# A change to a kernel

A Trainium2 kernel in raw Bass. Each change is traced through the code before it is run; then its result is given, and at the end why.

## The inputs

From the reference program:

~~~python
D_MODEL = 1024
BATCH = 1
SEQ = 2048
DEPTH = 2
DEC_BATCH = 8
DEC_SEQ = 4
PAST_LEN = 2048
PAGE_SIZE = 128
N_A_LAYERS = DEPTH // 2
N_B_LAYERS = DEPTH - N_A_LAYERS
GLA_HEADS = 4
GLA_DK = D_MODEL // 2
GLA_DV = D_MODEL
GLA_DK_HEAD = GLA_DK // GLA_HEADS
GLA_DV_HEAD = GLA_DV // GLA_HEADS
GLA_GATE_RANK = 16
GLA_TAU = 16.0
GLA_CHUNK = 64
SB_HEADS = 16
SB_HEAD_DIM = D_MODEL // SB_HEADS
SB_WIDTH = SB_HEADS * SB_HEAD_DIM
SB_BIAS_INIT = -7.0
Q_BLOCK = 128
RMS_EPS = 1e-6
kernel_name = "yoco_gla_stickbreaking_step"
_drawn_inputs = setup_inputs
def setup_inputs(seed: int = 0) -> dict:
    key = jax.random.key(seed)
    ks = jax.random.split(key, 20)
    n_pages = PAST_LEN // PAGE_SIZE
    n_used = DEC_BATCH * n_pages
    n_phys = n_used + n_used // 4
    a_in = 2 * GLA_DK + 2 * GLA_DV + GLA_GATE_RANK
    nrm = jax.random.normal
    f32 = jnp.float32
    page_table = jax.random.permutation(ks[5], n_phys)[:n_used].reshape(DEC_BATCH, n_pages).astype(jnp.int32)
    return {
        "x_prompt": nrm(ks[0], (BATCH, SEQ, D_MODEL), f32),
        "x_sample": nrm(ks[1], (DEC_BATCH, DEC_SEQ, D_MODEL), f32),
        "state_gla": nrm(ks[2], (N_A_LAYERS, DEC_BATCH, GLA_HEADS, GLA_DK_HEAD, GLA_DV_HEAD), f32),
        "cache_k": nrm(ks[3], (n_phys, PAGE_SIZE, SB_HEADS, SB_HEAD_DIM), f32),
        "cache_v": nrm(ks[4], (n_phys, PAGE_SIZE, SB_HEADS, SB_HEAD_DIM), f32),
        "page_table": page_table,
        "g_norm_a": 1.0 + 0.05 * nrm(ks[6], (N_A_LAYERS, D_MODEL), f32),
        "w_in_a": nrm(ks[7], (N_A_LAYERS, D_MODEL, a_in), f32) * D_MODEL ** -0.5,
        "w_alpha2": nrm(ks[8], (N_A_LAYERS, GLA_GATE_RANK, GLA_DK), f32) * GLA_GATE_RANK ** -0.5,
        "b_alpha": 0.1 * nrm(ks[9], (N_A_LAYERS, GLA_DK), f32),
        "g_head_a": 1.0 + 0.05 * nrm(ks[10], (N_A_LAYERS, GLA_DV_HEAD), f32),
        "w_out_a": nrm(ks[11], (N_A_LAYERS, GLA_DV, D_MODEL), f32) * GLA_DV ** -0.5,
        "g_kv": 1.0 + 0.05 * nrm(ks[12], (D_MODEL,), f32),
        "w_kv": nrm(ks[13], (D_MODEL, 2 * SB_WIDTH), f32) * D_MODEL ** -0.5,
        "g_norm_b": 1.0 + 0.05 * nrm(ks[14], (N_B_LAYERS, D_MODEL), f32),
        "w_in_b": nrm(ks[15], (N_B_LAYERS, D_MODEL, 2 * SB_WIDTH), f32) * D_MODEL ** -0.5,
        "b_sb": SB_BIAS_INIT + 0.5 * nrm(ks[18], (N_B_LAYERS, SB_HEADS), f32),
        "w_out_b": nrm(ks[16], (N_B_LAYERS, SB_WIDTH, D_MODEL), f32) * SB_WIDTH ** -0.5,
        "g_final": 1.0 + 0.05 * nrm(ks[17], (D_MODEL,), f32),
    }
def setup_inputs(seed=0):
    import zlib
    import numpy as np
    out = dict(_drawn_inputs(seed))
    spreads = {}
    factors = {'cache_k': 2.708, 'g_norm_b': 8.0, 'b_sb': 7.609}
    for name, (base, spread) in spreads.items():
        noise = np.random.default_rng([zlib.crc32(name.encode()), seed]).standard_normal(out[name].shape)
        drawn = base * np.exp(spread * noise) if base else spread * noise
        out[name] = __import__('jax').numpy.asarray(drawn.astype(out[name].dtype))
    for name, factor in factors.items():
        out[name] = (out[name] * factor).astype(out[name].dtype)
    return out
~~~

## The kernel

This version passes the check below. Parts that the changes do not touch are left out, as marked.

~~~python
import math
from contextlib import ExitStack
import numpy as np
import concourse.bass as bass
from concourse import mybir
ALU = mybir.AluOpType
ACT = mybir.ActivationFunctionType
F32 = mybir.dt.float32
F32R = mybir.dt.float32r
BF16 = mybir.dt.bfloat16
I32 = mybir.dt.int32
ds = bass.ds
P = 128
D = 1024
KD = D // P
SEQ = 2048
NSEQ, TSEQ = 8, 4
SMP = NSEQ * TSEQ
TOK = SEQ + SMP
SPAN = 416
# ... lines 21 to 23 left out
GH, DK, DV = 4, 128, 256
RANK = 16
CHUNK = 64
NCK = SEQ // CHUNK
TAU = 16.0
NH, HD = 16, 64
# ... lines 30 to 33 left out
def over_tiles(engine, step, skip_first=False):
# ... lines 35 to 47 left out
class Scope:
# ... lines 49 to 54 left out
    def sb(self, name, shape, dt=F32):
        return self.stack.enter_context(self.nc.sbuf_tensor(f"{self.prefix}_{name}", shape, dt))
    def ps(self, name, shape, dt=F32):
        return self.stack.enter_context(self.nc.psum_tensor(f"{self.prefix}_{name}", shape, dt))
    def sem(self, name):
        sem = self.nc.alloc_semaphore(f"{self.prefix}_{name}")
        self.used.append(sem)
        return sem
    def sems(self, name, n):
        return [self.sem(f"{name}{i}") for i in range(n)]
# ... lines 65 to 80 left out
def normalise_project(nc, c, name, x_tile, job, tail):
    w_in, g, blocks, first_gate, gate_gain, dst = job
    with ExitStack() as stack:
        s = Scope(nc, stack, name)
        x_hi, x_lo = (s.sb(n, [P, KD, TOK], F32R) for n in ("x_hi", "x_lo"))
# ... lines 86 to 95 left out
        spans = [(q * SPAN, SPAN) for q in range(TOK // SPAN)]
        n_spans = len(spans)
# ... lines 98 to 100 left out
        h_in, w_in_sem, stored = s.sems("h_in", h_ring), s.sems("w_in", 2), s.sems("stored", 2)
        gain_in = s.sem("gain_in")
        eps_set, sumsq_made, root_made, rstd_made, xn_made, turned, x_hi_made, x_lo_made, w_scaled_made, w_hi_made, \
            w_lo_made, chunk_done, copied, gate_made = (s.sem(n) for n in (
# ... lines 105 to 143 left out
        def _(act):
            def parts(t):
# ... lines 146 to 166 left out
            def evict(n, i, b, width, gate, follows_gate):
                for q, (at, size) in enumerate(spans):
# ... lines 169 to 171 left out
                    act.activation(out[:, b, at:at + size], acc[:, q, 0:size],
                                   ACT.Sigmoid if gate else ACT.Copy).then_inc(copied, 1)
# ... lines 174 to 176 left out
        def _(dve):
            def multiply_gate(n, b):
                for q, (at, size) in enumerate(spans):
                    dve.wait_ge(copied, n * n_spans + (q + 1))
# ... lines 181 to 183 left out
            def split_weights(n, i, b, width, gate, follows_gate):
                dve.wait_ge(w_in_sem[b], 16 * i + 16)
                if from_tile(n, 1):
                    dve.wait_ge(w_lo_made, n)
# ... lines 188 to 191 left out
                if from_tile(n, 2):
                    dve.wait_ge(chunk_done, (n - 1) * n_spans)
                dve.tensor_copy(w_hi[:, b, :, 0:width], w_scaled[:, :, 0:width]).then_inc(w_hi_made, 1)
                dve.wait_ge(w_hi_made, n + 1)
                dve.tensor_tensor(w_lo[:, b, :, 0:width], w_scaled[:, :, 0:width],
                                  w_hi[:, b, :, 0:width].bitcast(F32), ALU.subtract).then_inc(w_lo_made, 1)
                if follows_gate:
                    multiply_gate(n - 1, 1 - b)
            def parts(t):
                n = rows_of(t)
                for u in (2 * t, 2 * t + 1):
                    dve.wait_ge(x_hi_made, u + 1)
                    dve.tensor_tensor(x_lo[:, part(u), t * P:t * P + n],
                                      turned_ps[:, u % turn_ring, :].rearrange("p (k n) -> p k n", n=P)[:, :, 0:n],
                                      x_hi[:, part(u), t * P:t * P + n].bitcast(F32),
                                      ALU.subtract).then_inc(x_lo_made, 1)
# ... lines 208 to 223 left out
        def _(pe):
            def products(b, q):
                at, size = spans[q]
                for k in range(KD):
                    for w, x in ((w_hi, x_hi), (w_lo, x_hi), (w_hi, x_lo)):
                        mm = pe.matmul(acc[:, q, 0:size], w[:, b, k, :], x[:, k, at:at + size],
                                       start=(k == 0 and w is w_hi and x is x_hi),
                                       stop=(k == KD - 1 and x is x_lo))
                mm.then_inc(chunk_done, 1)
            for t in range(n_tiles):
                n, b = rows_of(t), t % 2
                pe.wait_ge(xn_made, t + 1)
                for u in (2 * t, 2 * t + 1):
                    if u >= turn_ring:
                        pe.wait_ge(x_lo_made, u - turn_ring + 1)
                    for j in range(half):
                        k = (u % 2) * half + j
                        mm = pe.transpose(turned_ps[:, u % turn_ring, j * P:j * P + n], xn[0:n, b, k * P:(k + 1) * P],
                                          c.ident[0:n, 0:n])
                    mm.then_inc(turned, 1)
                for q in range(n_spans):
                    if tiles_of(q) == t:
                        pe.wait_ge(w_lo_made, 1)
                        pe.wait_ge(x_lo_made, 2 * t)
                        products(0, q)
            pe.wait_ge(x_lo_made, 2 * n_tiles)
            products(0, n_spans - 1)
            def step(n, i, b, width, gate, follows_gate):
                pe.wait_ge(w_lo_made, n + 1)
                for q in range(n_spans):
                    if follows_gate:
                        pe.wait_ge(gate_made, (n - first_gate - 1) * n_spans + (q + 1))
                    else:
                        pe.wait_ge(copied, (n - 1) * n_spans + (q + 1))
                    products(b, q)
            over_blocks(pe, step)
        @block.gpsimd
        def _(pool):
            def store(n, i, b, width, gate, follows_gate):
                if gate:
                    pool.wait_ge(gate_made, (n - first_gate) * n_spans + n_spans)
                else:
                    pool.wait_ge(copied, n * n_spans + n_spans)
                pool.wait_ge(gain_in, 32)
                pool.dma_start(dst[ds(n * P, width), :], out[0:width, b, :]).then_inc(stored[b], 16)
            store(0, 0, 0, P, False, False)
# ... lines 270 to 279 stand in the diff
        w_hi, w_lo = (s.sb(n, [P, 2, KD, P], F32R) for n in ("w_hi", "w_lo"))
# ... lines 281 to 287 stand in the diff
                               "chunk_done", "copied", "gate_made", "high_made", "low_made"))
# ... lines 289 to 305 stand in the diff
                    step(j, jb + 1, done + 1, done // 2, 1, (kind, no + 1), (kind, no))
                    with engine.Fori(1, count // 2) as i:
                        for b in range(2):
# ... lines 309 to 315 stand in the diff
                sp.dma_start(gain[:, j, :], g.rearrange("(k p) -> p k", p=P), allow_slow_non_contiguous=True).then_inc(gain_in, 16)
            def step(j, jb, n, i, b, this, last):
                if from_tile(n, 2):
# ... lines 319 to 335 stand in the diff
                    act.wait_ge(chunk_done, n * n_spans + (q + 1))
                    if q == 0 and from_tile(n, 2):
                        act.wait_ge(stored[b], 16 * i)
                    act.activation(out[:, b, at:at + size], acc[:, q, 0:size],
                                   ACT.Sigmoid if kind == "gate" else ACT.Copy).then_inc(copied, 1)
                    if kind == "parts":
                        if q == 0 and from_tile(no, 1):
                            act.wait_ge(parts_stored, no * 32)
                        act.activation(high(at, size), acc[:, q, 0:size], ACT.Copy).then_inc(high_made, 1)
            over_blocks(act, step)
        @block.vector
        def _(dve):
            dve.wait_ge(gain_in, 16 * len(jobs))
            def finish(n, b, kind, no):
                for q, (at, size) in enumerate(spans):
                    if kind == "gate":
                        dve.wait_ge(copied, n * n_spans + (q + 1))
                        dve.tensor_tensor(out[:, b, at:at + size], out[:, b, at:at + size], acc[:, q, 0:size],
                                          ALU.mult).then_inc(gate_made, 1)
                    elif kind == "parts":
                        dve.wait_ge(high_made, no * n_spans + (q + 1))
                        dve.tensor_tensor(low(at, size), acc[:, q, 0:size], high(at, size).bitcast(F32),
                                          ALU.subtract).then_inc(low_made, 1)
            def step(j, jb, n, i, b, this, last):
                dve.wait_ge(w_in[b], 16 * i + 16)
                if from_tile(n, 1):
                    dve.wait_ge(w_lo_made, n)
                dve.tensor_tensor(w_scaled[:, :, :], w_raw[:, b, :, :],
                                  gain[:, j, :].unsqueeze(2).broadcast_to([P, KD, P]),
                                  ALU.mult).then_inc(w_scaled_made, 1)
                dve.wait_ge(w_scaled_made, n + 1)
                if from_tile(n, 2):
                    dve.wait_ge(chunk_done, (n - 1) * n_spans)
                dve.tensor_copy(w_hi[:, b, :, :], w_scaled[:, :, :]).then_inc(w_hi_made, 1)
                dve.wait_ge(w_hi_made, n + 1)
# ... lines 371 to 381 stand in the diff
        def _(pe):
            def products(b, k, q):
                at, size = spans[q]
                for w, x in ((w_hi, x_hi), (w_lo, x_hi), (w_hi, x_lo)):
                    mm = pe.matmul(acc[:, q, 0:size], w[:, b, k, :], x[:, k, at:at + size],
                                   start=(k == 0 and w is w_hi and x is x_hi), stop=(k == KD - 1 and x is x_lo))
                return mm
# ... lines 389 to 400 stand in the diff
                    if last_kind == "gate":
                        pe.wait_ge(gate_made, last_no * n_spans + (q + 1))
                    else:
                        pe.wait_ge(copied, (n - 1) * n_spans + (q + 1))
                    if last_kind == "parts":
                        pe.wait_ge(low_made, last_no * n_spans + (q + 1))
                    for k in range(KD):
                        mm = products(b, k, q)
                    mm.then_inc(chunk_done, 1)
            over_blocks(pe, step)
        @block.gpsimd
        def _(pool):
            def step(j, jb, n, i, b, this, last):
                kind, no = this
                if kind == "gate":
                    pool.wait_ge(gate_made, no * n_spans + n_spans)
                else:
                    pool.wait_ge(copied, n * n_spans + n_spans)
                pool.wait_ge(gain_in, 16 * len(jobs))
                _, _, _, dst, row = jobs[j]
                pool.dma_start(dst[ds(jb * P + row, P), :], out[:, b, :]).then_inc(stored[b], 16)
                if kind == "parts":
                    pool.wait_ge(low_made, no * n_spans + n_spans)
                    pool.dma_start(parts[0][ds(no * P, P), :], high(0, SEQ).bitcast(F32)).then_inc(parts_stored, 16)
                    pool.dma_start(parts[1][ds(no * P, P), :], low(0, SEQ).bitcast(F32)).then_inc(parts_stored, 16)
            over_blocks(pool, step)
            pool.wait_ge(stored[0], 16 * (n_blocks // 2))
            pool.wait_ge(stored[1], 16 * (n_blocks // 2))
            pool.wait_ge(parts_stored, 32 * n_parts)
def gla(nc, c, projT, w_alpha2, b_alpha, state_in, state_prompt, state_sample, o_out, sums, early):
    q_rows, k_rows, v_rows, g_rows, r_rows = 0, GH * DK, 2 * GH * DK, 2 * GH * DK + GH * DV, 2 * GH * DK + 2 * GH * DV
    wide = BANK + SMP
    n_tiles = NT + 1
    with ExitStack() as stack:
        s = Scope(nc, stack, "gla")
        qT, kT, ktT = (s.sb(n, [P, NCH, wide]) for n in ("qT", "kT", "ktT"))
        vgT = s.sb("vgT", [P, NCH, 4, wide])
        rT = s.sb("rT", [RANK, TOK])
        logit, work = (s.sb(n, [P, NCH, wide]) for n in ("logit", "work"))
        b_sum, gap = (s.sb(n, [P, 2, wide]) for n in ("b_sum", "gap"))
        keep = s.sb("keep", [P, wide])
        w2, bias = s.sb("w2", [RANK, DK]), s.sb("bias", [P, 1])
        decay = s.sb("decay", [P, NCH, BANK // CHUNK])
        decay_smp = s.sb("decay_smp", [P, NSEQ])
        vg, vg_smp = s.sb("vg", [P, NCH, 4, 2 * DV]), s.sb("vg_smp", [SMP, 2 * DV])
        o, o_smp = s.sb("o", [P, NCH, 4, DV]), s.sb("o_smp", [SMP, DV])
        square = s.sb("square", [P, DV])
        ke = s.sb("ke", [P, 2, P])
        pT = s.sb("pT", [P, 2, P])
        S = s.sb("S", [P, 8, DV])
        s_in, s_new = s.sb("s_in", [P, NSEQ, DV]), s.sb("s_new", [P, NSEQ, DV])
        ke_smp, pT_smp = s.sb("ke_smp", [SMP, NSEQ, P]), s.sb("pT_smp", [SMP, SMP])
        q_smp = s.sb("q_smp", [P, NSEQ, SMP])
        tok_mask = s.sb("tok_mask", [P, NSEQ, SMP])
        row_mask = s.sb("row_mask", [SMP, NSEQ])
        may, may_smp = s.sb("may", [P, P], I32), s.sb("may_smp", [SMP, SMP], I32)
        mask_work, smp_work = s.sb("mask_work", [P, P]), s.sb("smp_work", [SMP, NSEQ, TSEQ])
        sumsq, sumsq_out = s.sb("sumsq", [P, n_tiles]), s.sb("sumsq_out", [P, n_tiles])
        log_scale = s.sb("log_scale", [P, 1])
        kp_ps, o_ps, ds_ps = (s.ps(n, [P, 2, BANK]) for n in ("kp", "o_acc", "ds"))
        tok_ps = s.ps("tok", [P, BANK])
        logit_ps = s.ps("logit_acc", [P, BANK])
        ld = {n: s.sem(f"in_{n}") for n in ("w2", "b", "s0")}
        in_q, in_k, in_v, in_g = (s.sems(f"in_{n}", NCH) for n in "qkvg")
        once, rest_in = s.sem("once_in"), s.sem("rest_in")
        masks, prep, logit_mm, logit_cp, abs_made, soft_exp, soft_log, log_sigmoid, summed, q_factor, decayed, \
            k_factor, gap_made, gap_factor, keyed, tok_t, tok_cp, kp_t, ke_cp, pt_cp, ds_mm, s_made, o_mm, smp_made, \
# ... lines 468 to 473 left out
        o_stored = s.sems("o_stored", NCH)
# ... lines 475 to 481 left out
        for t in range(NT):
# ... lines 483 to 485 left out
            order += [("gate", 0, t // 4 - 1)] if t % 4 == 1 and t > 4 else []
# ... lines 487 to 491 left out
        order += [("sample", 0), ("turn", 1, 1), ("gate", 0, NCH - 1), ("within", 1, 0)]
# ... lines 493 to 517 left out
        def _(sp):
            def span(h, u):
                at, n = u * BANK, span_size(u)
                sp.dma_start(qT[:, u, 0:n], projT[ds(h * DK + q_rows, DK), at:at + n]).then_inc(in_q[u], 16)
                sp.dma_start(kT[:, u, 0:n], projT[ds(h * DK + k_rows, DK), at:at + n]).then_inc(in_k[u], 16)
                for j, row, sem in ((2, g_rows, in_g[u]), (0, v_rows, in_v[u])):
                    sp.dma_start(vgT[:, u, j:j + 2, 0:n],
                                 projT[ds(h * DV + row, DV), at:at + n].rearrange("(b p) n -> p b n", p=P)
                                 ).then_inc(sem, 16)
# ... lines 527 to 532 left out
            def store_o(h, u):
                sp.wait_ge(gated, h * NCH + (u + 1 + FOUR))
                sp.dma_start(o_out[u * BANK:(u + 1) * BANK, :].rearrange("(t p) n -> p t n", p=P)
                             [:, :, ds(h * DV, DV)], o[:, u, :, :]).then_inc(o_stored[u], 16)
# ... lines 537 to 576 left out
        def _(pe):
            for stored in o_stored + [state_stored, smp_stored, o_smp_stored, sums_stored]:
                pe.sem_inc(stored, ONE)
            def run(h, items):
                def to_tokens(off, t):
# ... lines 582 to 587 left out
                    for j in range(4):
                        mm = pe.transpose(tok_ps[0:n, j * P:(j + 1) * P], vgT[:, u, j, at:at + n], c.ident[:, :])
# ... lines 590 to 618 left out
                def across(t):
                    u, at = place(t)
                    for half in range(2):
# ... lines 622 to 626 left out
                        mm = pe.matmul(o_ps[r, t % 2, 0:DV], qT[:, u, at + half * CHUNK:at + (half + 1) * CHUNK],
# ... lines 628 to 736 left out
        def _(dve):
# ... lines 738 to 743 left out
            def run(h, items):
# ... lines 745 to 788 left out
                for kind, off, *x in items:
# ... lines 790 to 797 left out
                    elif kind == "masks":
                        dve.wait_ge(masks, 16)
                        dve.tensor_copy(may[:, :], mask_work[:, :]).then_inc(prep, 1)
                        dve.tensor_copy(may_smp[:, :], smp_work[:, :, :].rearrange("p s n -> p (s n)")).then_inc(prep, 1)
# ... lines 802 to 835 left out
        def _(pool):
# ... lines 837 to 840 left out
            pool.memset(mask_work[:, :], 1.0).then_inc(masks, 1)
            pool.memset(may[:, :], 0).then_inc(masks, 1)
            pool.memset(smp_work[:, :, :], 1.0).then_inc(masks, 1)
# ... lines 844 to 846 left out
            pool.affine_select(out=keep[:, BANK:], in_=keep[:, BANK:], compare_op=ALU.not_equal, fill=0.0, base=0,
                               pattern=[[0, NSEQ], [1, TSEQ]], channel_multiplier=0).then_inc(masks, 1)
            pool.affine_select(out=tok_mask[:, :, :], in_=tok_mask[:, :, :], compare_op=ALU.is_ge, fill=0.0,
                               base=0, pattern=[[-TSEQ, NSEQ], [1, SMP]], channel_multiplier=0).then_inc(masks, 1)
            pool.affine_select(out=row_mask[:, :], in_=row_mask[:, :], compare_op=ALU.is_ge, fill=0.0,
                               base=0, pattern=[[-TSEQ, NSEQ]], channel_multiplier=1).then_inc(masks, 1)
            pool.affine_select(out=mask_work[:, :], in_=mask_work[:, :], compare_op=ALU.is_ge, fill=0.0,
                               base=0, pattern=[[1, P]], channel_multiplier=-1).then_inc(masks, 1)
            pool.affine_select(out=smp_work[:, :, :], in_=smp_work[:, :, :], compare_op=ALU.is_ge, fill=0.0,
                               base=0, pattern=[[-TSEQ, NSEQ], [0, TSEQ]], channel_multiplier=1).then_inc(masks, 1)
            pool.wait_ge(masks, 12)
            pool.affine_select(out=smp_work[:, :, :], in_=smp_work[:, :, :], compare_op=ALU.is_ge, fill=0.0,
                               base=0, pattern=[[TSEQ, NSEQ], [1, TSEQ]], channel_multiplier=-1).then_inc(masks, 1)
            pool.affine_select(out=tok_mask[:, :, :], in_=tok_mask[:, :, :], compare_op=ALU.is_gt, fill=0.0,
                               base=TSEQ, pattern=[[TSEQ, NSEQ], [-1, SMP]], channel_multiplier=0).then_inc(masks, 1)
            pool.affine_select(out=row_mask[:, :], in_=row_mask[:, :], compare_op=ALU.is_gt, fill=0.0,
                               base=TSEQ, pattern=[[TSEQ, NSEQ]], channel_multiplier=-1).then_inc(masks, 1)
            pool.memset(mask_work[0:CHUNK, CHUNK:], 0.0).then_inc(masks, 1)
            def run(h, items):
                def gate(u):
                    pool.wait_ge(o_cp, h * n_tiles + end_of(u))
                    if u == NCH - 1:
                        pool.tensor_tensor(o_smp[:, :], o_smp[:, :], vg_smp[:, DV:], ALU.mult)
                    pool.tensor_tensor(o[:, u, :, :], o[:, u, :, :], vg[:, u, :, DV:], ALU.mult).then_inc(gated, 1)
                for kind, off, *x in items:
                    if kind == "gate":
                        gate(*x)
                    elif kind == "exp_q":
# ... lines 875 to 877 left out
                        if u == NCH - 1:
                            pieces = [(BANK, NSEQ, TSEQ)] + pieces
                        for lo, m, size in pieces:
                            v = b_sum[:, u % 2, lo:lo + m * size].rearrange("p (c l) -> p c l", l=size)
                            last = pool.tensor_tensor(gap[:, u % 2, lo:lo + m * size].rearrange("p (c l) -> p c l", l=size),
                                                      v[:, :, size - 1:size].broadcast_to([P, m, size]), v, ALU.subtract)
                        last.then_inc(gap_made, 1)
                    elif kind in ("exp_k", "keys"):
# ... lines 886 to 889 left out
                            pool.wait_ge(q_factor, span_no)
                            pool.tensor_tensor(qT[:, u, 0:n], qT[:, u, 0:n], work[:, u, 0:n], ALU.mult).then_inc(keyed, 1)
                            pool.wait_ge(in_k[u], loads)
                            pool.wait_ge(k_factor, span_no)
                            pool.tensor_tensor(ktT[:, u, 0:n], kT[:, u, 0:n], logit[:, u, 0:n], ALU.mult).then_inc(keyed, 1)
                        else:
                            pool.wait_ge(gap_factor, span_no)
# ... lines 897 to 908 stand in the diff
def out_project(nc, c, name, o_in, sums, early, residual, h_out, xnT):
    with ExitStack() as stack:
        s = Scope(nc, stack, name)
        w_late = s.sb("w_late", [P, KD - early.count, D])
        w_hi, w_lo = (s.sb(n, [P, KD, D], F32R) for n in ("w_hi", "w_lo"))
        o = s.sb("o", [P, 2, D])
        oT_hi, oT_lo = (s.sb(n, [P, 2, KD, P], F32R) for n in ("oT_hi", "oT_lo"))
        res, h, xn = (s.sb(n, [P, 2, D]) for n in ("res", "h", "xn"))
        square = s.sb("square", [P, D])
# ... lines 918 to 921 left out
        oT_ps, y_ps, t_ps = s.ps("oT", [P, KD * P]), s.ps("y", [P, 2, D]), s.ps("t", [P, KD * P])
        w_in, o_in_sem, res_in = s.sems("w_in", KD - early.count), s.sems("o_in", 2), s.sems("res_in", 2)
        h_stored, x_stored = s.sems("h_stored", 2), s.sems("x_stored", 2)
        sums_in, root_o_made, rstd_o_made, o_scaled, eps_set, w_hi_made, w_lo_made, o_turned, hi_made, lo_made, y_made, h_made, sumsq_made, root_made, \
            rstd_made, xn_made, x_turned, x_copied = (s.sem(n) for n in (
                "sums_in", "root_o_made", "rstd_o_made", "o_scaled", "eps_set", "w_hi_made", "w_lo_made", "o_turned", "hi_made", "lo_made", "y_made", "h_made",
                "sumsq_made", "root_made", "rstd_made", "xn_made", "x_turned", "x_copied"))
        block = stack.enter_context(nc.Block())
        def w_raw(k):
            return early.raw[:, k, :] if k < early.count else w_late[:, k - early.count, :]
        def over_tiles(engine, step, skip_first=False):
# ... lines 933 to 937 left out
        def _(sp):
            sp.dma_start(sum_o[:, :, :], sums.rearrange("h p t -> p h t")).then_inc(sums_in, 16)
            def step(t, i, b):
                n = rows_of(t)
                if from_tile(t, 2):
                    sp.wait_ge(o_turned, t - 1)
                sp.dma_start(o[0:n, b, :], o_in[ds(t * P, n), :]).then_inc(o_in_sem[b], 16)
# ... lines 945 to 950 stand in the diff
            over_tiles(sp, step, skip_first=True)
        @block.scalar
        def _(act):
            act.wait_ge(eps_set, 1)
            def round_weights(ks):
                for k in ks:
                    act.wait_ge(early.loaded[k] if k < early.count else w_in[k - early.count], 16)
                    act.activation(w_hi[:, k, :], w_raw(k), ACT.Copy).then_inc(w_hi_made, 1)
            round_weights(range(2))
            act.wait_ge(sums_in, 16)
            act.activation(root_o[:, :, :], sum_o[:, :, :], ACT.Sqrt, scale=1.0 / DV, bias=eps[:, :]).then_inc(root_o_made, 1)
            def norm(t, i, b):
# ... lines 963 to 966 left out
                act.activation(square[0:n, :], h[0:n, b, :], ACT.Square,
                               accum_out=sumsq[0:n, b:b + 1]).then_inc(sumsq_made, 1)
                act.wait_ge(sumsq_made, t + 1)
                act.activation(root[0:n, b:b + 1], sumsq[0:n, b:b + 1], ACT.Sqrt, scale=1.0 / D,
                               bias=eps[0:n, :]).then_inc(root_made, 1)
            def step(t, i, b):
                n = rows_of(t)
                if from_tile(t, 2):
                    act.wait_ge(y_made, t - 1)
                act.wait_ge(o_turned, t + 1)
                act.activation(oT_hi[:, b, :, 0:n], oT_ps[:, :].rearrange("p (k n) -> p k n", n=P)[:, :, 0:n],
                               ACT.Copy).then_inc(hi_made, 1)
                if from_tile(t, 1):
                    norm(t - 1, lagged(i, b), 1 - b)
            round_weights(range(2, early.count))
            step(0, 0, 0)
            round_weights(range(early.count, KD))
# ... lines 984 to 986 left out
        def _(dve):
            dve.memset(eps[:, :], EPS).then_inc(eps_set, 1)
            def weights_rest(ks):
                for k in ks:
                    dve.wait_ge(w_hi_made, k + 1)
                    dve.tensor_tensor(w_lo[:, k, :], w_raw(k), w_hi[:, k, :].bitcast(F32), ALU.subtract).then_inc(w_lo_made, 1)
# ... lines 993 to 996 left out
            def scale_heads(t, i, b):
                n = rows_of(t)
                dve.wait_ge(o_in_sem[b], 16 * i + 16)
                dve.tensor_tensor(o[0:n, b, :].rearrange("p (h d) -> p h d", h=GH), o[0:n, b, :].rearrange("p (h d) -> p h d", h=GH),
                                  rstd_o[0:n, :, t:t + 1].broadcast_to([n, GH, DV]), ALU.mult).then_inc(o_scaled, 1)
# ... lines 1002 to 1018 left out
            def copy_x(t, i, b):
                n = rows_of(t)
                dve.wait_ge(x_turned, t + 1)
                if from_tile(t, 2):
                    dve.wait_ge(x_stored[b], 16 * i)
                dve.tensor_scalar(xT[:, b, :, 0:n], t_ps[:, :].rearrange("p (k n) -> p k n", n=P)[:, :, 0:n],
                                  1.0, None, ALU.mult).then_inc(x_copied, 1)
            def step(t, i, b):
                n = rows_of(t)
                if t < NT:
                    scale_heads(t + 1, (t + 1) // 2, 1 - b)
                dve.wait_ge(hi_made, t + 1)
                if from_tile(t, 2):
                    dve.wait_ge(y_made, t - 1)
                src = oT_ps[:, :].rearrange("p (k n) -> p k n", n=P)[:, :, 0:n]
                dve.tensor_tensor(oT_lo[:, b, :, 0:n], src, oT_hi[:, b, :, 0:n].bitcast(F32),
                                  ALU.subtract).then_inc(lo_made, 1)
                if from_tile(t, 1):
                    after(t - 1, lagged(i, b), 1 - b)
                    finish(t - 1, lagged(i, b), 1 - b)
                if from_tile(t, 2):
                    copy_x(t - 2, i - 1, b)
# ... lines 1041 to 1050 left out
        def _(pe):
            def turn(t, i, b):
# ... lines 1053 to 1056 left out
                for k in range(KD):
                    mm = pe.transpose(oT_ps[:, k * P:k * P + n], o[0:n, b, k * P:(k + 1) * P], c.ident[0:n, 0:n])
                mm.then_inc(o_turned, 1)
            def turn_x(t, i, b):
# ... lines 1061 to 1064 left out
                for k in range(KD):
                    mm = pe.transpose(t_ps[:, k * P:k * P + n], xn[0:n, b, k * P:(k + 1) * P], c.ident[0:n, 0:n])
                mm.then_inc(x_turned, 1)
            def products(t, i, b):
# ... lines 1069 to 1072 left out
                for j in range(D // BANK):
                    for k in range(KD):
                        if by_part and j == 0:
                            pe.wait_ge(w_lo_made, k + 1)
                        for w, x in ((w_hi, oT_hi), (w_lo, oT_hi), (w_hi, oT_lo)):
                            mm = pe.matmul(y_ps[:, b, j * BANK:(j + 1) * BANK], x[:, b, k, :],
# ... lines 1079 to 1082 left out
            def step(t, i, b):
                turn(t, i, b)
                if from_tile(t, 1):
                    products(t - 1, lagged(i, b), 1 - b)
                if from_tile(t, 2):
                    turn_x(t - 2, i - 1, b)
# ... lines 1089 to 1094 left out
            def step(t, i, b):
                n = rows_of(t)
                pool.wait_ge(h_made, t + 1)
                pool.wait_ge(eps_set, 1)
                pool.dma_start(h_out(t), h[0:n, b, :]).then_inc(h_stored[b], 16)
                pool.wait_ge(x_copied, t + 1)
                pool.wait_ge(eps_set, 1)
                pool.dma_start(xnT.rearrange("(k p) n -> p k n", p=P)[:, :, ds(t * P, n)],
                               xT[:, b, :, 0:n]).then_inc(x_stored[b], 16)
# ... lines 1104 to 1110 left out
def logit_steps(phase):
    spans = {
# ... lines 1113 to 1137 left out
    for n, (_, pair, _, g, j) in enumerate(values):
# ... lines 1139 to 1155 left out
def prompt_attention(nc, c, projT, parts, b_sb, k_out, v_out, oT, new):
# ... lines 1157 to 1175 left out
    products, weights, saved = [0], [0], [0]
    for _, _, _, t, h, lo, hi, carried in z_items:
# ... lines 1178 to 1188 left out
    with ExitStack() as stack:
# ... lines 1190 to 1311 left out
        def _(pe):
            def turn_weights(h, pair, phase, g, j):
# ... lines 1314 to 1317 left out
                for t in range(first_tile, 4 * g + 4):
                    mm = pe.transpose(wT_ps[:, h, (t % 4) * P:(t % 4 + 1) * P],
# ... lines 1320 to 1367 left out
            for i, (kind, pair, *x) in enumerate(order):
# ... lines 1369 to 1371 left out
                elif kind == "turn":
                    m, = x
                    ring = ring_no[(kind, pair, m)]
                    for e, (src, sem) in enumerate(((raw_k, in_raw_k), (raw_v, in_raw_v))):
                        pe.wait_ge(sem[m % 2], 16 * (2 * pair + m // 2 + 1))
                        pe.wait_ge(copied[e], ring)
                        for j in range(4):
                            mm = pe.transpose(wT_ps[:, e, j * P:(j + 1) * P], src[:, m % 2, j * P:(j + 1) * P],
# ... lines 1380 to 1502 left out
def sample_attention_and_out(nc, c, new, cache_k, cache_v, k_out, v_out, oT, w_out, residual, gain, y_out):
# ... lines 1504 to 1519 left out
    with ExitStack() as stack:
# ... lines 1521 to 1543 left out
        k_in, v_in, w_in = s.sems("k_in", k_ring), s.sems("v_in", v_ring), s.sems("w_in", KD)
# ... lines 1545 to 1550 left out
        w_hi_made, w_lo_made, hi_made, lo_made, y_made, h_made, sumsq_made, root_made, rstd_made, normed = (
# ... lines 1552 to 1661 left out
        def _(pe):
            def turn_half(n, e):
# ... lines 1664 to 1669 left out
                for j in range(4):
                    hp = half * e + j
                    mm = pe.transpose(kT_ps[:, u % turn_ring, j * P:(j + 1) * P],
                                      k_pages[:, n % k_ring, hp * P:(hp + 1) * P], c.ident[:, :])
                mm.then_inc(k_turned, 1)
            def logits(q, n):
# ... lines 1676 to 1690 left out
                for m in range(half):
                    for col in range(4):
                        seq, h_ = col // 2, col % 2
                        keys = newT[:, h_ * half + m, :] if n == 0 else kT[:, seq, h_ * half + m, :]
                        mm = pe.matmul(z_ps[col * tile_rows:(col + 1) * tile_rows, at % 2, 0:size_of(n)],
# ... lines 1696 to 1698 left out
            def turn_weights(q, n):
# ... lines 1700 to 1705 left out
                if n == 0:
                    mm = pe.transpose(wT_ps[:, 0:P], w_new[:, :], c.ident[:, :])
                else:
                    for p in range(4):
                        mm = pe.transpose(wT_ps[:, p * P:(p + 1) * P], w_old[:, at % 2, p * P:(p + 1) * P], c.ident[:, :])
                mm.then_inc(w_turned, 1)
            def values(q, n, p):
# ... lines 1713 to 1719 left out
                for col in range(4):
# ... lines 1721 to 1728 left out
                    mm = pe.matmul(o_ps[col * tile_rows:(col + 1) * tile_rows, :],
# ... lines 1730 to 1732 left out
            def fold(q):
                pe.wait_ge(o_copied, q + 1)
                slot = (q + 1) * n_w % 2
                for head in range(NH):
                    e, hp = head % 2, head // 2
                    mm = pe.matmul(z_ps[HD * e:HD * (e + 1), slot, 256 + hp * 8:256 + (hp + 1) * 8],
# ... lines 1739 to 1742 left out
            def out_products(t, j, k0, k1):
# ... lines 1744 to 1751 left out
                for k in range(k0, k1):
                    for x, wt in ((oT_hi, w_hi), (oT_hi, w_lo), (oT_lo, w_hi)):
                        mm = pe.matmul(y_ps[:, :], x[:, t % 2, k, :], wt[:, k, j * BANK:(j + 1) * BANK],
# ... lines 1755 to 1758 left out
            for n in range(4):
                for j in range(4):
                    mm = pe.transpose(spare[n][:, j * P:(j + 1) * P], newT[:, 4 * n + j, :], c.ident[:, :])
# ... lines 1762 to 1766 left out
            for q in range(n_pairs):
                for n in range(n_w):
# ... lines 1769 to 1777 left out
                    for p in range(4):
                        halves = [(m, e) for m in turned_in(q, n, p) for e in range(2)]
# ... lines 1780 to 1877 left out
        def _(dve):
# ... lines 1879 to 1897 left out
            def weights(q, n):
# ... lines 1899 to 1909 left out
            def gate(q):
# ... lines 1911 to 1915 left out
            def low_part(t):
# ... lines 1917 to 1922 left out
                dve.tensor_tensor(oT_lo[:, t % 2, :, 0:n], src, oT_hi[:, t % 2, :, 0:n].bitcast(F32),
                                  ALU.subtract).then_inc(lo_made, 1)
# ... lines 1925 to 1954 left out
            for k in range(KD):
                dve.wait_ge(w_hi_made, k + 1)
                dve.tensor_tensor(w_lo[:, k, :], w_raw(k), w_hi[:, k, :].bitcast(F32), ALU.subtract).then_inc(w_lo_made, 1)
            dve.wait_ge(gain_in, 16)
            low_part(0)
            for q in range(n_pairs):
                if q + 1 < n_pairs:
                    queries(q + 1)
                for n in range(n_w):
# ... lines 1964 to 1968 left out
                    elif q + 1 < n_pairs:
                        weights(q + 1, 0)
                    if n == 0 and q >= 1:
                        gate(q - 1)
# ... lines 1973 to 1981 left out
            gate(n_pairs - 1)
# ... lines 1983 to 1988 left out
def trunk(nc, x_prompt, x_sample, state_gla, cache_k, cache_v, page_table, g_norm_a, w_in_a, w_alpha2, b_alpha,
          g_head_a, w_out_a, g_kv, w_kv, g_norm_b, w_in_b, b_sb, w_out_b, g_final, y_prompt, y_sample,
# ... lines 1991 to 1997 left out
    xnT, oT = (nc.dram_tensor(n, (D, TOK), F32).ap() for n in ("xnT", "oT"))
    o_gla, h_mid = (nc.dram_tensor(n, (TOK, D), F32).ap() for n in ("o_gla", "h_mid"))
    proj_a = nc.dram_tensor("proj_a", (w_in_a.shape[2], TOK), F32).ap()
    proj_b = nc.dram_tensor("proj_b", (4 * D, TOK), F32).ap()
    parts_b = [nc.dram_tensor(n, (2 * D, SEQ), F32).ap() for n in ("kq_hi", "kq_lo")]
    sums = nc.dram_tensor("sums", (GH, P, NT + 1), F32).ap()
    x_of = tile_of(rows(x_prompt), rows(x_sample))
    h_of = tile_of(h_mid[0:SEQ, :], h_mid[SEQ:TOK, :])
    class Constants:
        pass
    with ExitStack() as stack:
        c = Constants()
        c.scope = Scope(nc, stack, "const")
# ... lines 2011 to 2024 stand in the diff
                                 g_final, tile_of(rows(y_prompt), rows(y_sample)))
INPUTS = ("x_prompt", "x_sample", "state_gla", "cache_k", "cache_v", "page_table", "g_norm_a", "w_in_a", "w_alpha2",
          "b_alpha", "g_head_a", "w_out_a", "g_kv", "w_kv", "g_norm_b", "w_in_b", "b_sb", "w_out_b", "g_final")
OUTPUTS = (("y_prompt", (1, SEQ, D)), ("y_sample", (NSEQ, TSEQ, D)), ("state_gla_prompt", (1, 1, GH, DK, DV)),
           ("state_gla_sample", (1, NSEQ, GH, DK, DV)), ("k_prompt", (1, SEQ, NH, HD)), ("v_prompt", (1, SEQ, NH, HD)),
           ("k_sample", (NSEQ, TSEQ, NH, HD)), ("v_sample", (NSEQ, TSEQ, NH, HD)))
def kernel(**inputs):
# ... lines 2032 to 2044 left out
~~~

## The check

Each version is built for the chip and then run in the instruction-level simulator with its race detector on. The run must end, and the outputs must be finite and agree with the reference within bounds. A version can fail by a data race, a semaphore race, a deadlock, NaN or inf, wrong values, a read of memory that it has not written, or a refusal by the build. The simulator fills memory that was never written with NaN and refuses most reads of bytes that still belong to an earlier tile.

## Change 1, to the kernel above

~~~diff
--- before.py
+++ after.py
@@ -270,10 +270,9 @@
             over_blocks(pool, store)
             pool.wait_ge(stored[0], 16 * (blocks // 2 + 1))
             pool.wait_ge(stored[1], 16 * (blocks // 2))
-def project(nc, c, name, xnT, jobs, parts):
+def project(nc, c, name, xnT, jobs, parts, early):
     with ExitStack() as stack:
         s = Scope(nc, stack, name)
-        slab = s.sb("slab", [P, 2, TOK])
         x_hi, x_lo = (s.sb(n, [P, KD, TOK], F32R) for n in ("x_hi", "x_lo"))
         w_raw = s.sb("w_raw", [P, 2, KD, P])
         w_scaled = s.sb("w_scaled", [P, KD, P])
@@ -281,7 +280,7 @@
         gain = s.sb("gain", [P, len(jobs), KD])
         out = s.sb("out", [P, 2, TOK])
         acc = s.ps("acc", [P, TOK // SPAN, BANK])
-        slab_in, w_in, stored = s.sems("slab_in", 2), s.sems("w_in", 2), s.sems("stored", 2)
+        w_in, stored = s.sems("w_in", 2), s.sems("stored", 2)
         gain_in, parts_stored = s.sem("gain_in"), s.sem("parts_stored")
         x_hi_made, x_lo_made, w_scaled_made, w_hi_made, w_lo_made, chunk_done, copied, gate_made, high_made, low_made = (
             s.sem(n) for n in ("x_hi_made", "x_lo_made", "w_scaled_made", "w_hi_made", "w_lo_made",
@@ -289,17 +288,17 @@
         block = stack.enter_context(nc.Block())
         spans = [(q * SPAN, SPAN) for q in range(TOK // SPAN)]
         n_spans = len(spans)
-        n_blocks = sum(count for _, _, kinds, _, _ in jobs for _, count in kinds)
-        n_parts = sum(count for _, _, kinds, _, _ in jobs for kind, count in kinds if kind == "parts")
+        halves = [slice(0, KD // 2), slice(KD // 2, KD)]
+        n_blocks = sum(count for _, _, kinds, _, _ in jobs for _, count, _ in kinds)
+        n_parts = sum(count for _, _, kinds, _, _ in jobs for kind, count, _ in kinds if kind == "parts")
         def high(at, size):
-            return slab[:, 0, at:at + size].bitcast(F32R)
+            return early.area[:, at:at + size].bitcast(F32R)
         def low(at, size):
-            return slab[:, 1, at:at + size].bitcast(F32R)
+            return early.area[:, TOK + at:TOK + at + size].bitcast(F32R)
         def over_blocks(engine, step, skip_first=False):
             last, done, used = (None, 0), 0, {"parts": 0, "plain": 0, "gate": 0}
             for j, (_, _, kinds, _, _) in enumerate(jobs):
-                jb = 0
-                for kind, count in kinds:
+                for kind, count, jb in kinds:
                     no = used[kind]
                     if done or not skip_first:
                         step(j, jb, done, done // 2, 0, (kind, no), last)
@@ -309,7 +308,7 @@
                             step(j, i * 2 + (jb + b), i * 2 + (done + b), i + done // 2, b, (kind, i * 2 + (no + b)),
                                  (kind, i * 2 + (no + b - 1)))
                     used[kind], last = no + count, (kind, no + count - 1)
-                    jb, done = jb + count, done + count
+                    done += count
         @block.sync
         def _(sp):
             for j, (_, g, _, _, _) in enumerate(jobs):
@@ -319,17 +318,17 @@
                     sp.wait_ge(w_scaled_made, n - 1)
                 src = jobs[j][0].rearrange("(k p) n -> p k n", p=P)[:, :, ds(jb * P, P)]
                 sp.dma_start(w_raw[:, b, :, :], src).then_inc(w_in[b], 16)
-            step(0, 0, 0, 0, 0, None, None)
-            for k in range(KD):
-                if k >= 2:
-                    sp.wait_ge(x_lo_made, k - 1)
-                sp.dma_start(slab[:, k % 2, :], xnT[k * P:(k + 1) * P, :]).then_inc(slab_in[k % 2], 16)
+            step(0, jobs[0][2][0][2], 0, 0, 0, None, None)
+            for q in range(2, n_spans):
+                sp.wait_ge(x_lo_made, 2 * (q - 1))
+                early.load_span(sp, xnT, q)
             over_blocks(sp, step, skip_first=True)
         @block.scalar
         def _(act):
-            for k in range(KD):
-                act.wait_ge(slab_in[k % 2], 16 * (k // 2 + 1))
-                act.activation(x_hi[:, k, :], slab[:, k % 2, :], ACT.Copy).then_inc(x_hi_made, 1)
+            for q, (at, size) in enumerate(spans):
+                act.wait_ge(early.span_in[q % 2], 16 * (q // 2 + 1))
+                for ks in halves:
+                    act.activation(x_hi[:, ks, at:at + size], early.span(q)[:, ks, :], ACT.Copy).then_inc(x_hi_made, 1)
             def step(j, jb, n, i, b, this, last):
                 kind, no = this
                 for q, (at, size) in enumerate(spans):
@@ -371,11 +370,13 @@
                 dve.tensor_tensor(w_lo[:, b, :, :], w_scaled[:, :, :],
                                   w_hi[:, b, :, :].bitcast(F32), ALU.subtract).then_inc(w_lo_made, 1)
                 finish(n - 1, 1 - b, *last)
-            step(0, 0, 0, 0, 0, ("parts", 0), (None, 0))
-            for k in range(KD):
-                dve.wait_ge(x_hi_made, k + 1)
-                dve.tensor_tensor(x_lo[:, k, :], slab[:, k % 2, :], x_hi[:, k, :].bitcast(F32),
-                                  ALU.subtract).then_inc(x_lo_made, 1)
+            for q, (at, size) in enumerate(spans):
+                for i, ks in enumerate(halves):
+                    dve.wait_ge(x_hi_made, 2 * q + i + 1)
+                    dve.tensor_tensor(x_lo[:, ks, at:at + size], early.span(q)[:, ks, :], x_hi[:, ks, at:at + size].bitcast(F32),
+                                      ALU.subtract).then_inc(x_lo_made, 1)
+                if q == 0:
+                    step(0, 0, 0, 0, 0, ("plain", 0), (None, 0))
             over_blocks(dve, step, skip_first=True)
             finish(n_blocks - 1, 1, "gate", 0)
         @block.tensor
@@ -389,12 +390,12 @@
             def step(j, jb, n, i, b, this, last):
                 pe.wait_ge(w_lo_made, n + 1)
                 if not from_tile(n, 1):
-                    for k in range(KD):
-                        pe.wait_ge(x_lo_made, k + 1)
-                        for q in range(n_spans):
+                    for q in range(n_spans):
+                        for k in range(KD):
+                            if k % (KD // 2) == 0:
+                                pe.wait_ge(x_lo_made, 2 * q + k // (KD // 2) + 1)
                             mm = products(b, k, q)
-                            if k == KD - 1:
-                                mm.then_inc(chunk_done, 1)
+                        mm.then_inc(chunk_done, 1)
                     return
                 last_kind, last_no = last
                 for q, (at, size) in enumerate(spans):
@@ -897,12 +898,18 @@
                             pool.wait_ge(keyed, (span_no - 1) * N_KEYED + 2)
                             pool.tensor_tensor(kT[:, u, 0:n], kT[:, u, 0:n], gap[:, u % 2, 0:n], ALU.mult).then_inc(keyed, 1)
             over_heads(pool, run)
-class EarlyWeights:
+class EarlyLoads:
     def __init__(self, nc, stack, w_out):
         s = Scope(nc, stack, "early")
         self.count, self.w_out = 6, w_out
-        self.raw = s.sb("w", [P, self.count, D])
-        self.loaded = s.sems("w_in", self.count)
+        self.area = s.sb("area", [P, 2 * KD * SPAN])
+        self.raw = self.area[:, 0:self.count * D].rearrange("p (k n) -> p k n", n=D)
+        self.loaded, self.span_in = s.sems("w_in", self.count), s.sems("span_in", 2)
+    def span(self, q):
+        return self.area[:, q % 2 * KD * SPAN:(q % 2 + 1) * KD * SPAN].rearrange("p (k n) -> p k n", n=SPAN)
+    def load_span(self, sp, xnT, q):
+        sp.dma_start(self.span(q), xnT.rearrange("(k p) n -> p k n", p=P)[:, :, q * SPAN:(q + 1) * SPAN]
+                     ).then_inc(self.span_in[q % 2], 16)
     def load(self, sp):
         for k in range(self.count):
             sp.dma_start(self.raw[:, k, :], self.w_out[k * P:(k + 1) * P, :]).then_inc(self.loaded[k], 16)
@@ -945,6 +952,12 @@
                 if from_tile(t, 2):
                     sp.wait_ge(h_made, t - 1)
                 sp.dma_start(res[0:n, b, :], residual(t)).then_inc(res_in[b], 16)
+                if t in (8, 12):
+                    q = t // 4 - 2
+                    sp.wait_ge(w_lo_made, early.count)
+                    for b in range(2):
+                        sp.wait_ge(x_stored[b], 16 * len(range(b, -(-(q + 1) * SPAN // P), 2)))
+                    early.load_span(sp, xnT, q)
             step(0, 0, 0)
             for k in range(early.count, KD):
                 sp.dma_start(w_raw(k), early.w_out[k * P:(k + 1) * P, :]).then_inc(w_in[k - early.count], 16)
@@ -2011,14 +2024,14 @@
         build_constants(nc, c)
         full = w_in_a.shape[2] // P
         normalise_project(nc, c, "proja", x_of, (w_in_a[0], g_norm_a[0], full, 2 * GH * DK // P + GH * DV // P, g_head_a[0], proj_a), w_in_a.shape[2] - full * P)
+        kinds = [("plain", KD, KD), ("parts", KD, 0)], [("parts", KD, 0), ("gate", KD, KD)]
         with ExitStack() as weights:
-            early = EarlyWeights(nc, weights, w_out_a[0])
+            early = EarlyLoads(nc, weights, w_out_a[0])
             gla(nc, c, proj_a, w_alpha2[0], b_alpha[0], state_gla[0], state_prompt[0, 0], state_sample[0],
                 o_gla, sums, early)
             out_project(nc, c, "outa", o_gla, sums, early, x_of, h_of, xnT)
-        kinds = [("parts", D // P), ("plain", D // P)], [("parts", D // P), ("gate", D // P)]
-        project(nc, c, "projb", xnT, [(w_kv, g_kv, kinds[0], proj_b, 0), (w_in_b[0], g_norm_b[0], kinds[1], proj_b, 2 * D)],
-                parts_b)
+            project(nc, c, "projb", xnT, [(w_kv, g_kv, kinds[0], proj_b, 0), (w_in_b[0], g_norm_b[0], kinds[1], proj_b, 2 * D)],
+                    parts_b, early)
         new = SampleInputs(nc, stack, proj_b, b_sb[0], page_table)
         prompt_attention(nc, c, proj_b, parts_b, b_sb[0], heads(k_prompt), heads(v_prompt), oT, new)
         sample_attention_and_out(nc, c, new, cache_k, cache_v, heads(k_sample), heads(v_sample), oT, w_out_b[0], h_of,
~~~

### Trace

1. The hunks in order.
 - `project` gains `early` and loses `slab` and `slab_in`.
 - `halves` is added. `kinds` entries become triples `(kind, count, jb)`.
 - `high`/`low` now alias `early.area[0:2080]` and `[2080:4160]`.
 - `over_blocks` takes `jb` from the triple.
 - SP loads column spans 2..4 through `early.load_span`. ACT and DVE split x per span and half. DVE's first weight step moves after span 0.
 - PE's first block runs q outer and k inner.
 - `EarlyWeights` becomes `EarlyLoads`, with `area` [P, 6656], `raw` as a view, and `span_in[2]`.
 - SP in `out_project` loads spans 0 and 1 at t = 8 and 12.
 - `trunk` keeps `early` open over `project` and puts plain before parts.

2. Layout of `area`. TOK = 2048 + 32 = 2080, SPAN = 416, so there are 5 spans. Span slot 0 is elements 0..3327 and slot 1 is 3328..6655. `raw` covers 0..6143 as 6 × 1024. `high` and `low` end at 4160. All lie inside 6656 elements.

3. Does `project` still fit? x_hi and x_lo take 133120 B, w_raw 8192, w_scaled 4096, w_hi and w_lo 16384, gain 64, out 16640 and area 26624, which makes 205120. The identity adds 512. Against about 208 KiB there is room of about 7,200 B.

4. Does `gla` fit? The area grows from 24576 to 26624 while its tensors live. With NCH 4 and wide 544:
 - qT, kT, ktT 26112; vgT 34816; rT 8320; logit and work 17408; b_sum and gap 8704; keep 2176: 97536.
 - w2 is [16, 128] = 512; bias 4; decay 128; decay_smp 32: 98212.
 - vg 32768, vg_smp 2048, o 16384, o_smp 1024, square 1024, ke 1024, pT 1024, S 8192: 161700.
 - s_in and s_new 16384, ke_smp 4096, pT_smp 128, q_smp 1024, tok_mask 1024, row_mask 32: 184388.
 - may 512, may_smp 128, mask_work 512, smp_work 128, sumsq pair 136, log_scale 4: 185808.
 Adding 26624 and a 512 B identity gives 212944, which is 48 B under 212992. The Trainium skill's SBUF page gives about 208 KiB usable after the descriptor scratch. Per-tensor padding or another constant would pass that line, but the lines that decide it (`build_constants`, the rest of the constants) are left out. On printed bytes it fits. This remains the open risk.

5. Is `raw` dead when span 0 lands at t = 8? SP waits `w_lo_made >= 6`. DVE's k-th subtract waits `w_hi_made >= k + 1`, so both the ACT and DVE reads of slots 0..5 have completed. The same wait covers span 1.

6. Are the xnT columns in DRAM? At t = 8, q = 0, `-(-(1)*416//128)` = 4. Both parities give 2 tiles, so the waits are 32 and 32, covering tiles 0..3 = 512 columns. At t = 12, q = 1, the ceiling of 6.5 is 7. Parity 0 has 4 tiles (64) and parity 1 has 3 (48), covering 896 columns against the needed 832. Could two stores in flight on one `x_stored[b]` fake the count? `copy_x` waits `x_stored[b] >= 16*i` before refilling xT, so each parity has one in flight. The full count means landed data, as the Trainium skill's DMA page says.

7. Could SP block itself there? `x_stored` for tile 3 needs `copy_x(3)`, in DVE step 5, which also scales tile 6. SP issued the o and res loads through tile 8 before the wait. At t = 12 tile 6 is needed: step 8, scaling tile 9, already issued. No cycle. Rebinding `b` is harmless, because nothing in `step` after the loop uses `b`.

8. Is `t in (8, 12)` a comparison on Python integers? The local `over_tiles` is left out, but the same steps use `if t < NT` and call `scale_heads(t + 1, ...)` with row counts picked by `rows_of`, which fits an unrolled loop.

9. `project`, SP. q = 2 waits `x_lo_made >= 2` (span 0, both halves), q = 3 waits 4 and q = 4 waits 6. Each frees exactly the slot being refilled. ACT's earlier read is covered, because DVE waited for `x_hi_made`. ACT waits `span_in` 16, 16, 32, 32, 48. The second load of slot 0 is issued only after the first was consumed, so the increments do not mix.

10. DVE, q = 0: `x_hi_made` 1 and 2 give `x_lo_made` 1 and 2, then the weight step for block 0. It waits `w_in[0] >= 16`, which SP issues before its span waits. Last trip, q = 4: `x_hi_made` 9 and 10. PE waits `w_lo_made >= 1`, then `x_lo_made` 2q+1 at k = 0 and 2q+2 at k = 4, ending at 10. One `chunk_done` per span keeps the 5-per-block count. `start` falls on k = 0 of each bank, and each bank closes its own group.

11. The first `w_raw` load uses jb = 8, matching block 0 as plain. The order is plain 8..15, parts 0..7, parts 0..7 of job 1, gate 8..15. In the plain loop i = 1, b = 0 gives jb 10 and n 2. `no` for parts still runs 0..15, so `parts` rows are unchanged, as are rows `jb * P + row` of `dst`.

12. Removed order: `high` formerly wrote `slab` at n = 0, now `area` at n = 8. ACT waits `chunk_done >= 41` there. PE reached it only after `x_lo_made >= 10`, so every span read is over. Parts to parts at n = 16: `from_tile(8, 1)` makes ACT wait `parts_stored >= 256`. PE waits `low_made >= 7*5 + q + 1`. DVE's `low` follows `high_made`, itself behind that store wait.

13. Lifetime: `early` closes after `project`, whose pool ends with `parts_stored >= 32 * n_parts`. The loads of spans 0 and 1 cross the block boundary with their own semaphores, and ACT waits on them before reading.

14. Weighing: no race, short wait or cycle appears. The riskiest new access is the span 0 DMA over live weights, closed by `sp.wait_ge(w_lo_made, early.count)` and the two `x_stored` waits. The main threat is a build refusal in `gla`, where 48 B remain on the printed sum. The forecast is a pass, with space the principal doubt.

Verdict before the run: it passes the check (chance of passing: 64 in 100).

### Result

The version was refused by the build.

~~~text
AssertionError: ran out of SBUF while allocating tensor gla_mask_work (dt.float32[128, 128]); need 512B, have 128B (base=229216, top=229344)
  line 2055, in kernel: trunk(nc, *args)
  line 2030, in trunk: gla(nc, c, proj_a, w_alpha2[0], b_alpha[0], state_gla[0], state_prompt[0, 0], state_sample[0],
  line 458, in gla: mask_work, smp_work = s.sb("mask_work", [P, P]), s.sb("smp_work", [SMP, NSEQ, TSEQ])
  line 56, in sb: return self.stack.enter_context(self.nc.sbuf_tensor(f"{self.prefix}_{name}", shape, dt))
~~~

## Trying a fix

The build stops in `gla` at `mask_work`, which needs 512 B and has 128 (top 229344 less base 229216). `mask_work`, `smp_work`, the `sumsq` pair and `log_scale` still need 512 + 128 + 136 + 4 = 780 B, so `gla` is at least 652 B short. Step 4 found only 48 B of room on printed bytes; padding or left-out constants likely take more. The line that set it off is `self.area = s.sb("area", [P, 2 * KD * SPAN])`: 26624 B, where the old weights took 24576, held across `gla`. A repair must free more than 652 B there. During `gla`, `raw` covers only elements 0..6143, so 6144..6655, exactly the 2048 B added, lie idle. `mask_work`, `smp_work` and `tok_mask` (128 + 32 + 256 elements) can live there without shrinking the span slots or altering the early loads.

~~~diff
--- before.py
+++ after.py
@@ -453,8 +453,9 @@
         ke_smp, pT_smp = s.sb("ke_smp", [SMP, NSEQ, P]), s.sb("pT_smp", [SMP, SMP])
         q_smp = s.sb("q_smp", [P, NSEQ, SMP])
-        tok_mask = s.sb("tok_mask", [P, NSEQ, SMP])
+        tok_mask = early.spare[:, 0:NSEQ * SMP].rearrange("p (s n) -> p s n", n=SMP)
         row_mask = s.sb("row_mask", [SMP, NSEQ])
         may, may_smp = s.sb("may", [P, P], I32), s.sb("may_smp", [SMP, SMP], I32)
-        mask_work, smp_work = s.sb("mask_work", [P, P]), s.sb("smp_work", [SMP, NSEQ, TSEQ])
+        mask_work = early.spare[:, NSEQ * SMP:NSEQ * SMP + P]
+        smp_work = early.spare[0:SMP, NSEQ * SMP + P:NSEQ * SMP + P + SMP].rearrange("p (s n) -> p s n", n=TSEQ)
         sumsq, sumsq_out = s.sb("sumsq", [P, n_tiles]), s.sb("sumsq_out", [P, n_tiles])
         log_scale = s.sb("log_scale", [P, 1])
@@ -905,4 +906,5 @@
         self.area = s.sb("area", [P, 2 * KD * SPAN])
         self.raw = self.area[:, 0:self.count * D].rearrange("p (k n) -> p k n", n=D)
+        self.spare = self.area[:, self.count * D:2 * KD * SPAN]
         self.loaded, self.span_in = s.sems("w_in", self.count), s.sems("span_in", 2)
     def span(self, q):
~~~

Three allocations of 1024, 512 and 128 B go, 1664 B against a shortage of at least 652, which leaves ample space for padding of the small tensors. The views use 416 of 512 spare elements and are disjoint from each other and `raw`. Span 1 overwrites them only in `out_project`, after `gla` has ended. The risks are a left-out use of `tok_mask` that a view does not support, and a race or deadlock in the span loads that the refusal hid. Chance of passing: 84 in 100.

The patched version passed the check.

The build now accepts `gla` and the run passes, so 1664 B were enough; the patched version was not run on a chip. The patch cures the fault. It gives up no overlap and no part of the change, but the three masks now depend on elements 6144..6559 being left to them by everything else while `gla` uses them. `early.count` cannot grow past 6, with or without the patch, because 7 × 1024 elements would exceed the 6656 of `area`. Left-out uses of `tok_mask` accepted the view. Padding as the cause of the missing bytes stays unproven.

## Why change 1 failed

The rule comes from the message: the bytes of all tensors live at once, with padding, have to end at or below top, which lies 32 B under the 224 KiB per partition on the Trainium skill's SBUF page. Before the change the early array was 2048 B smaller, so the same tensors ended below that line.

On a chip. The build refuses this version, so no program exists and nothing reaches a chip.

The trace in hindsight. Step 4 went wrong. Its sum, "212944, which is 48 B under 212992", is arithmetically right but counted the constants as one 512 B identity and every tensor at its bare size. It named padding and further constants as risks, then said "On printed bytes it fits", so a margin of 48 B was taken as a fit.

The small shapes were printed: `bias` 4 B, `sumsq` and `sumsq_out` 68 B each, `log_scale` 4 B. If the allocator rounds each to 32 B, which is an inference here, they add 28 + 56 + 28 = 112 B and reach 213056, over the limit before any other constant.

Step 14 named the right place and the right kind of failure but ranked it below a pass. The sum in step 3 and the semaphore counts of steps 6, 9 and 10 recount correctly, and the patched version's pass showed no second fault behind the refusal.

To carry over. When a buffer that outlives several phases grows, sum SBUF for the fullest phase with each small tensor rounded up and all constants allowed for. A margin of a few dozen bytes on bare sizes is no evidence that it fits.
